# A change to a kernel

A Trainium2 kernel in raw Bass. Each change is traced through the code before it is run; then its result is given, and at the end why.

## The inputs

From the reference program:

~~~python
D_MODEL = 1024
BATCH = 1
SEQ = 512
DEPTH = 2
GRID_W = 64
CTX_LEN = 256
HEAD_DIM = 64
MIX_WIDTH = D_MODEL
ATT_WIDTH = MIX_WIDTH // 2
RET_WIDTH = MIX_WIDTH // 4
FOURIER_WIDTH = MIX_WIDTH - ATT_WIDTH - RET_WIDTH
ATT_Q_HEADS = ATT_WIDTH // HEAD_DIM
ATT_KV_HEADS = ATT_Q_HEADS // 4
ATT_GROUP = ATT_Q_HEADS // ATT_KV_HEADS
KV_WIDTH = ATT_KV_HEADS * HEAD_DIM
WINDOW = 128
BLOCK = 128
RET_HEADS = RET_WIDTH // HEAD_DIM
RET_CHUNK = 128
FOURIER_GROUPS = 4
FOURIER_DIM = FOURIER_WIDTH // FOURIER_GROUPS
PROJ_SIZES = (ATT_WIDTH, KV_WIDTH, KV_WIDTH, RET_WIDTH, RET_WIDTH, RET_WIDTH, RET_WIDTH, RET_WIDTH, FOURIER_WIDTH)
PROJ_WIDTH = ATT_WIDTH + 2 * KV_WIDTH + 5 * RET_WIDTH + FOURIER_WIDTH
D_FF = 4 * D_MODEL
N_MOD = 6
ROPE_BASE = 10000.0
EPS = 1e-6
NEG_INF = -1e30
kernel_name = 'hybrid_parallel_heads_dit_block'
_drawn_inputs = setup_inputs
def setup_inputs(seed: int = 0) -> dict:
    key = jax.random.key(seed)
    ks = jax.random.split(key, 20)
    f32 = jnp.float32
    def nrm(k, shape, scale):
        return jax.random.normal(k, shape, f32) * scale
    base_logit = jnp.asarray(np.log(2.0 ** (5 + np.arange(RET_HEADS)) - 1.0), f32)
    return {
        'x': nrm(ks[0], (BATCH, SEQ, D_MODEL), 1.0),
        'c': nrm(ks[1], (BATCH, D_MODEL), 1.0),
        'ctx': nrm(ks[2], (BATCH, CTX_LEN, D_MODEL), 1.0),
        'c_ctx': nrm(ks[3], (D_MODEL,), 1.0),
        'w_mod': nrm(ks[4], (DEPTH, D_MODEL, N_MOD * D_MODEL), 0.5 * D_MODEL ** -0.5),
        'b_mod': nrm(ks[5], (DEPTH, N_MOD * D_MODEL), 0.01),
        'norm1_g': 1.0 + nrm(ks[6], (DEPTH, D_MODEL), 0.01),
        'norm2_g': 1.0 + nrm(ks[7], (DEPTH, D_MODEL), 0.01),
        'w_in': nrm(ks[8], (DEPTH, D_MODEL, PROJ_WIDTH), D_MODEL ** -0.5),
        'w_out': nrm(ks[9], (DEPTH, MIX_WIDTH, D_MODEL), MIX_WIDTH ** -0.5),
        'q_norm_g': 1.0 + nrm(ks[10], (DEPTH, HEAD_DIM), 0.01),
        'k_norm_g': 1.0 + nrm(ks[11], (DEPTH, HEAD_DIM), 0.01),
        'attn_sink': nrm(ks[12], (DEPTH, ATT_Q_HEADS), 0.5),
        'ret_decay_logit': base_logit[None, None, :] + nrm(ks[13], (DEPTH, 2, RET_HEADS), 0.1),
        'ret_gn_g': 1.0 + nrm(ks[14], (DEPTH, RET_WIDTH), 0.01),
        'fourier_w': nrm(ks[15], (DEPTH, FOURIER_GROUPS, FOURIER_DIM, FOURIER_DIM), FOURIER_DIM ** -0.5),
        'w_ff1': nrm(ks[16], (DEPTH, D_MODEL, D_FF), D_MODEL ** -0.5),
        'w_ff2': nrm(ks[17], (DEPTH, D_FF, D_MODEL), D_FF ** -0.5),
    }
def setup_inputs(seed=0):
    import zlib
    import numpy as np
    out = dict(_drawn_inputs(seed))
    spreads = {}
    factors = {'norm1_g': 8.0,
     'norm2_g': 8.0,
     'q_norm_g': 8.0,
     'k_norm_g': 8.0,
     'attn_sink': 8.0,
     'ret_gn_g': 8.0}
    for name, (base, spread) in spreads.items():
        noise = np.random.default_rng([zlib.crc32(name.encode()), seed]).standard_normal(out[name].shape)
        drawn = base * np.exp(spread * noise) if base else spread * noise
        out[name] = jnp.asarray(drawn.astype(out[name].dtype))
    for name, factor in factors.items():
        out[name] = (out[name] * factor).astype(out[name].dtype)
    return out
~~~

## The kernel

This version passes the check below. Parts that the changes do not touch are left out, as marked.

~~~python
import concourse.bass as bass
from concourse import mybir
from contextlib import ExitStack
P = 128
D, DEPTH, LAT, CTX = 1024, 2, 512, 256
KT = D // P
NT, NL = (LAT + CTX) // P, LAT // P
COLS = LAT + CTX
HD = 64
FL, FC = LAT // 2 + 1, CTX // 2 + 1
GROUPS = [(0, 512), (512, 512), (1024, 512), (1536, 512), (2048, 256)]
DFF = 4096
CHUNK = 4
NCHUNK = DFF // P // CHUNK
UE = 1024
UP, UO, UF = 18, 8, 64
TAIL = 12
BASE = [0, UP + UO + UF + TAIL]
# ... lines 19 to 25 stand in the diff
WARM = 8
T_ID, T_ROPE = 0, 128
T_TMP = T_ROPE + NL * 256
TMP_DPOS, TMP_DNEG, TMP_MPOS, TMP_MNEG, TMP_C, TMP_S, TMP_IDX, TMP_XI = 0, 128, 256, 384, 512, 640, 768, 772
TMP_W = TMP_XI + 2 * P
T_MASK = T_TMP + TMP_W
TABLE = T_MASK + 2 * 5 * P
def proj_tiles(layer):
    out = []
    for g, (_, n) in enumerate(GROUPS):
        for t in range(NT):
            if layer == DEPTH - 1 and t >= NL and g in (0, 3, 4):
                continue
            out.append((g, t, 256 if (layer == DEPTH - 1 and t >= NL and g == 1) else n))
    return out
def build(nc, a):
# ... lines 42 to 46 left out
    def overlay(*plans):
        got = []
        for n, plan in enumerate(plans):
            inner = ExitStack()
            target = stack if n == len(plans) - 1 else inner
            got.append([target.enter_context(nc.sbuf_tensor(*p)) for p in plan])
            inner.close()
        return got
    X = sb("X", [P, KT, COLS])
# ... lines 56 to 64 stand in the diff
        [("Hhi", [P, 2, CHUNK, COLS], f32r), ("Hlo", [P, 2, CHUNK, COLS], f32r), ("tmpt", [P, 1536], fp32)],
        [("Shi", [P, STASH, UE], f32r), ("Slo", [P, STASH, UE], f32r)],
# ... lines 67 to 74 stand in the diff
        [("skip_qT", [P, 4, COLS], fp32), ("skip_kT", [P, COLS], fp32), ("masks", [P, 2, 5 * P], fp32)],
        [("qT", [P, 4, COLS], fp32), ("kT", [P, COLS], fp32), ("rqT", [P, 2, COLS], fp32), ("rkT", [P, 2, COLS], fp32)])
    raw = sb("raw", [P, 2, UE])
    (qs,), (W3,), (modraw,) = overlay([("qs", [P, 2, 2, 4, P], f32r)], [("W3", [P, 2, UE], f32r)], [("modraw", [P, 2, UE], fp32)])
    Whi = sb("Whi", [P, 2, UE], f32r)
    Wlo = sb("Wlo", [P, 2, UE], f32r)
    raw3 = macc[:, :, :].rearrange("p a b -> p (a b)")
    raws = [raw[:, 0, :], raw[:, 1, :], raw3]
    whis = [Whi[:, 0, :], Whi[:, 1, :], W3[:, 0, :]]
    wlos = [Wlo[:, 0, :], Wlo[:, 1, :], W3[:, 1, :]]
# ... lines 85 to 87 left out
    warm = sb("warm", [P, 1])
# ... lines 89 to 109 left out
    ssq = sb("ssq", [P, NT, 10])
# ... lines 111 to 117 left out
    epst = sb("epst", [P, 1])
# ... lines 119 to 124 left out
    ps6, ps7 = pb("ps6", 512), pb("ps7", 512)
    tokbank = [psA[:, 0:512], psA[:, 512:1024], psB[:, 0:512], psB[:, 512:1024], psS[:, 0:512], psS[:, 512:1024]]
    names = """consts_in late_in xa_in xb_in third_hi third_lo mid_step dft_in row_copied row_turned tmp_in stored rows_T par_ready csil_ready mod_pe mod_first mod_used mod_step modp_ready mod_red mod_evac xT_ready x_ready
        stat_sq stat_done sq_sum rt_sqrt rstd_ready rb_ready dve a_full a_hi a_lo_even a_lo_odd hi_done lo_done unit_done proj_ready p_ready qk_var qk_sqrt
        q_ready k_ready rq_ready rk_ready tr_ready tr_evac za_evac zb_evac zc_evac y_ready y_hi y_lo
# ... lines 130 to 136 stand in the diff
    modat_in = [stack.enter_context(nc.semaphore(f"modat_in{i}")) for i in range(NSA)]
    modst_in = [stack.enter_context(nc.semaphore(f"modst_in{i}")) for i in range(NST)]
    evac_index, n = {}, 0
    for l in range(DEPTH):
        for g, t, _ in proj_tiles(l):
# ... lines 142 to 144 left out
    CW = [COLS, LAT]
    LATENT, CONTEXT, BOTH = (0, LAT), (LAT, COLS), (0, COLS)
# ... lines 147 to 149 left out
    LIN_FF = [16, LIN[1] + 8]
    RES = [0, 88]
    RES_FF = [16, RES[1] + 8]
    HID = [0, 36]
# ... lines 154 to 168 left out
    ITEMS = []
# ... lines 170 to 209 left out
    def kl_at(g):
        return klk[:, 3 * g:3 * g + 3, 256:512]
    NST_E = 2 * (NT - 1)
    Q_TR = [TR_FIRST[l] + TT[l] + 3 for l in range(DEPTH)]
    def norm_at(j):
        return (Tb, Ab)[j // 2 % 2][:, j % 2, :]
    OUT_PARTS = ((0, 3), (3, 6), (6, 7), (7, 8))
# ... lines 217 to 223 stand in the diff
        return S[a_lo_name(j)], 4 * n + j // 2 + 1
    TAIL0 = UP + UO + 64
    THIRD = BASE[1] + UP + UO + 2
    def in_tail(u):
        return TAIL0 <= u < BASE[1]
# ... lines 229 to 275 left out
    def _(sp):
        def w_load(u, slot, dst, src, first):
            if not first:
                sp.wait_ge(S["lo_done"], (slot_before(u) if isinstance(u, int) else u - 2) + 1)
            sp.dma_start(dst, src).then_inc(raw_in[slot], 16)
# ... lines 281 to 285 left out
        r2 = lambda slot: raw[:, slot, :].rearrange("p (k n) -> p k n", k=2)
# ... lines 287 to 290 left out
        def proj_src(l, u):
            g, part = u // 4, u % 4
            c0, n = GROUPS[g]
            k = 2 if n == 512 else 4
            v = a["w_in"][l].rearrange("(k p) n -> p k n", p=P)
            return v[:, part * k:(part + 1) * k, c0:c0 + n]
# ... lines 297 to 300 left out
        def tmp_load(l):
# ... lines 302 to 304 left out
            sp.dma_start(tmpt[:, 0:TMP_W], a["table"][:, T_TMP:T_MASK]).then_inc(S["tmp_in"], 16)
# ... lines 306 to 310 left out
        sp.dma_start(rows[0:96, 0, :], a["b_mod"].rearrange("l (t p) -> (l t) p", p=P)).then_inc(con, 16)
        for i, nme in enumerate(("norm1_g", "norm2_g")):
            sp.dma_start(rows[16 * i:16 * i + 16, 1, :], a[nme].rearrange("l (t p) -> (l t) p", p=P)).then_inc(con, 16)
        sp.dma_start(rows[32:40, 1, :], a["c"].rearrange("o (t p) -> (o t) p", p=P)).then_inc(con, 16)
        sp.dma_start(rows[40:48, 1, :], a["c_ctx"].rearrange("(t p) -> t p", p=P)).then_inc(con, 16)
        def first_mod(i):
            if i >= NST:
                before = i - NST
                sp.wait_ge(S[("mod_first", "mod_pe")[before % 2]], before // 2 + 1)
            w = 8 * (1 - i % 2) + i // 2
            sp.dma_start(modst[:, i % NST, :].rearrange("p (k n) -> p k n", k=2), mod_src(0, w // 4, w % 4)).then_inc(modst_in[i % NST], 16)
        def x_load(half, sem):
            for t in range(NT):
                rows_ = a["x"][0, t * P:(t + 1) * P] if t < NL else a["ctx"][0, (t - NL) * P:(t - NL + 1) * P]
                sp.dma_start(Xin[:, t, half * 512:half * 512 + 512], rows_[:, half * 512:half * 512 + 512]).then_inc(S[sem], 16)
        for i in range(16):
            first_mod(i)
            if i == 2:
# ... lines 329 to 336 stand in the diff
        sp.dma_start(dlog[:, :, :], a["ret_decay_logit"].rearrange("l a h -> l (a h)").partition_broadcast(P)).then_inc(late_, 16)
        tmp_load(0)
        def beside(w):
            m_load(w, w % 2, m2(w % 2), mod_src(0, w // 4, w % 4))
        def amid(i):
# ... lines 342 to 345 left out
            sp.dma_start(modat[:, i % NSA, :].rearrange("p (k n) -> p k n", k=2), mod_src(0, 7 + i // 4, i % 4)).then_inc(modat_in[i % NSA], 16)
# ... lines 347 to 349 left out
        for l in range(DEPTH):
            u0 = BASE[l]
            for u in range(UP):
                dst = (r2 if u < 16 else r4)((u0 + u) % 2)
                if u0 + u >= 2:
                    w_load(u0 + u, (u0 + u) % 2, dst, proj_src(l, u), False)
# ... lines 356 to 370 left out
            for u in range(2, UO):
                if u == 3:
                    sp.wait_ge(S["xq_ready"], 2 * (l * NT + TT[l]))
                    sp.wait_ge(S["sc_ready"], l * NT + TT[l])
                    for i in (0, 1):
                        sp.dma_start(masks[:, i, :], a["table"][:, T_MASK + i * 5 * P:T_MASK + (i + 1) * 5 * P]).then_inc(S[("mask_even", "mask_odd")[i]], 16)
# ... lines 377 to 389 left out
            def half(c, mod):
# ... lines 391 to 421 left out
            for i, (w, c, k) in enumerate(last):
                u = uf + 60 + i
                x = raws[slot_of(u)]
                if u == TAIL0:
                    sp.wait_ge(S["mod_evac"], 24)
# ... lines 427 to 430 left out
        for m0, m1 in OUT_PARTS:
            sp.wait_ge(S["out_a"], m1)
            sp.dma_start(a["out"][0].rearrange("(t p) d -> p t d", p=P)[:, :, m0 * P:m1 * P], outs[:, :, m0 * P:m1 * P]).then_inc(S["stored"], 16)
        sp.wait_ge(S["stored"], 16 * len(OUT_PARTS))
    @blk.gpsimd
    def _(pool):
        nc.gpsimd.memset(WCS[:, :, :, :], 0.0).then_inc(S["pool_init"], 1)
        nc.gpsimd.memset(ones[:, :], 1.0).then_inc(S["pool_init"], 1)
        nc.gpsimd.memset(epst[:, :], EPS).then_inc(S["pool_init"], 1)
        nc.gpsimd.memset(SD[:, :, :, :, :], 0.0).then_inc(S["sd_zero"], 1)
        def low_parts(u0, u1):
            with pool.Fori(u0 // 2, u1 // 2) as i:
                for s in range(2):
                    pool.wait_ge(S["hi_done"], i * 2 + s + 1)
                    nc.gpsimd.tensor_tensor(Wlo[:, s, :], raw[:, s, :], Whi[:, s, :], ALU.subtract).then_inc(S["lo_done"], 1)
        def low_part(u):
            pool.wait_ge(S["hi_done"], u + 1)
            nc.gpsimd.tensor_tensor(Wlo[:, u % 2, :], raw[:, u % 2, :], Whi[:, u % 2, :], ALU.subtract).then_inc(S["lo_done"], 1)
        steps = [0, 0]
        def rotate(v, t, ready, out_sem):
# ... lines 451 to 461 left out
            nc.gpsimd.tensor_tensor(v, tmp[:, 0:256], tmp[:, 256:512], ALU.add).then_inc(out_sem, 1)
        def norm(n):
            c0, c1 = NORMS[n][2]
            for j in range(1, KT, 2):
                pool.wait_ge(S["a_hi"], 8 * n + j + 1)
                nc.gpsimd.tensor_tensor(Alo[:, j, c0:c1], norm_at(j)[:, c0:c1], Ahi[:, j, c0:c1], ALU.subtract).then_inc(S["a_lo_odd"], 1)
        def mid(i):
# ... lines 469 to 472 left out
            x = [src[:, kk * MCH:(kk + 1) * MCH].unsqueeze(1).to_broadcast([P, 2, MCH]) for kk in range(2)]
            col = [csil[:, 2 * part + kk, :].unsqueeze(2).to_broadcast([P, 2, MCH]) for kk in range(2)]
            steps[1] += 1
            nc.gpsimd.tensor_tensor(acc if part == 0 else macc[:, :, :], x[0], col[0], ALU.mult).then_inc(S["mid_step"], 1)
            pool.wait_ge(S["mid_step"], steps[1])
            if part:
                steps[1] += 1
                nc.gpsimd.tensor_tensor(acc, acc, macc[:, :, :], ALU.add).then_inc(S["mid_step"], 1)
                pool.wait_ge(S["mid_step"], steps[1])
            nc.gpsimd.tensor_tensor(macc[:, :, :], x[1], col[1], ALU.mult).then_inc(S["mod_step"], 3)
            pool.wait_ge(S["mod_step"], wd * 3 + 3)
            nc.gpsimd.tensor_tensor(acc, acc, macc[:, :, :], ALU.add).then_inc(S["mod_used"], 1)
        def low_stash(i):
            if i == 0:
                pool.wait_ge(S["mod_used"], MID + 8 - MOD0)
            if i == NSA:
                pool.wait_ge(S["modp_ready"], 7)
# ... lines 490 to 495 stand in the diff
                norm(0)
                low_parts(2, 10)
                pool.wait_ge(S["late_in"], 48)
                for i in range(8):
# ... lines 500 to 502 left out
                    rotate(Pk[:, i % 4, 256:512] if i < 4 else Pr[:, i % 4, 0:256], i % 4, evac_index[0, 1 if i < 4 else 2, i % 4],
# ... lines 504 to 508 left out
            pool.wait_ge(S["unit_done"], UP * (l + 1))
# ... lines 510 to 534 left out
            nc.gpsimd.memset(klk[:, :, 256:512].bitcast(fp32), 0.0).then_inc(S["kl_zero"], 1)
            pool.wait_ge(S["kl_zero"], l + 1)
            for g in range(2):
# ... lines 538 to 541 left out
                nc.gpsimd.tensor_tensor(kl_at(g)[q], thirds(kT[q, :]), thirds(kh[q, g, :]), ALU.subtract).then_inc(S["kl_ready"], 1)
            pool.wait_ge(S["kl_ready"], 2 * l + 2)
            for t in range(TT[l]):
# ... lines 545 to 554 left out
                nc.gpsimd.tensor_tensor(sum_at(t), cent_at(t)[:, 0:256], cent_at(t)[:, 256:512], ALU.add).then_inc(S["ro_ready"], 1)
            uf = BASE[l] + UP + UO
            if l == 0:
# ... lines 558 to 568 left out
                for u in range(uf + 60, BASE[1] + 2):
                    pool.wait_ge(S["hi_done"], u + 1)
                    i = slot_of(u)
                    nc.gpsimd.tensor_tensor(wlos[i], raws[i], whis[i], ALU.subtract).then_inc(S["lo_done"], 1)
            else:
# ... lines 574 to 577 left out
                pool.wait_ge(S["hi_done"], THIRD + 1)
                nc.gpsimd.memset(spare[:, 0:1], 0.0).then_inc(S["lo_done"], 1)
# ... lines 580 to 583 left out
    def _(act):
        def hi(slot, round_, sem, value):
# ... lines 586 to 588 left out
            nc.scalar.activation(whis[slot], raws[slot], ACT.Copy).then_inc(S["hi_done"], 1)
        def hi_static(u):
            if u < UNITS:
                sem, value = unit_through(slot_before(u)) if u >= 2 else (None, 0)
                if u == TAIL0:
                    sem, value = "mod_used", MOD1 + 48 - MOD0
                hi(slot_of(u), raw_count(u) - 1, sem, value)
        act_count = [0]
        def link(ins):
            ins.then_inc(S["act"], 1)
            act_count[0] += 1
            act.wait_ge(S["act"], act_count[0])
        def hi_stash(i):
# ... lines 602 to 606 left out
            nc.scalar.activation(Shi[:, i, :], raw[:, u % 2, :], ACT.Copy).then_inc(S["hi_done"], 1)
        def stat_squares(n, m, ready, value):
# ... lines 609 to 614 left out
            nc.scalar.activation(sqb[:, m % 2, c0:c1], X[:, m, c0:c1], ACT.Square).then_inc(S["stat_sq"], 1)
        def norm_root(n):
            t0, t1 = NORMS[n][2][0] // P, NORMS[n][2][1] // P
            act.wait_ge(S["stat_done"], n + 1)
            sums = psS[:, t0:t1] if n else ssq[:, :, 0]
            nc.scalar.activation(rstd[:, 0, t0:t1], sums, ACT.Sqrt, scale=1.0 / D, bias=epst[:, 0:1]).then_inc(S["rt_sqrt"], 1)
        def norm_hi(n, k):
# ... lines 622 to 627 left out
            last.then_inc(S["a_hi"], 1)
# ... lines 629 to 632 left out
        def prep(l):
            act.wait_ge(S["prep_lg"], 4 * l + 1)
            link(nc.scalar.activation(lgt[:, 1, 0:8], lgt[:, 0, 0:8], ACT.Exp, scale=-1.0))
            nc.scalar.activation(lgt[:, 2, 0:8], lgt[:, 1, 0:8], ACT.Ln, bias=1.0).then_inc(S["prep_e"], 1)
        def qk_root(l):
            act.wait_ge(S["qk_var"], l + 1)
            nc.scalar.activation(srt[:, :, :], ssq[:, :, :], ACT.Sqrt).then_inc(S["qk_sqrt"], 1)
        def prep_tables(l):
# ... lines 641 to 643 left out
            for d in range(2):
                dist = tmpt[:, (TMP_DPOS, TMP_DNEG)[d]:(TMP_DPOS, TMP_DNEG)[d] + P]
                for h in range(4):
                    nc.scalar.activation(decay[:, d, HPOS[h], :], dist, ACT.Exp, scale=lgt[:, 3, 4 * d + h:4 * d + h + 1]).then_inc(S["prep_act"], 1)
                nc.scalar.activation(ZE[:, d, :], lg[:, 4 * d:4 * d + 4], ACT.Exp, scale=tmpt[:, TMP_IDX + d:TMP_IDX + d + 1]).then_inc(S["prep_act"], 1)
                for q in range(2):
# ... lines 650 to 692 stand in the diff
                if last_of_group:
                    g = u // 4
                    if g == 4:
                        act.wait_ge(S["prep_dm"], 2 * l + 2)
                    for j, (gg, t, w) in enumerate(tiles):
                        if gg != g:
                            continue
                        sem, value = proj_signal(l, g, t)
                        act.wait_ge(S[sem], value)
                        dst, src = PG[g][:, t, 0:w], tokbank[t][:, 0:w]
# ... lines 703 to 708 left out
                        else:
                            nc.scalar.activation(dst, src, ACT.Silu if g == 3 else ACT.Copy).then_inc(S["p_ready"], 1)
# ... lines 711 to 736 left out
            def key_hi(g):
                for half_ in range(2):
                    nc.scalar.activation(kh[64 * half_:64 * half_ + 64, g, :], kT[64 * g:64 * g + 64, :], ACT.Copy).then_inc(S["kq_hi"], 1)
# ... lines 740 to 745 left out
            if l == 0:
                act.wait_ge(S["mod_used"], DFT_FIRST[0] + NL + 1 - MOD0)
                for s in range(2):
                    zc = psS[:, s * 512:(s + 1) * 512].rearrange("p (a b) -> p a b", a=2)
                    nc.scalar.activation(Zc[:, s, :, 0:FC], zc[:, :, 0:FC], ACT.Copy)
                    nc.scalar.activation(Zc[:, s, :, FC:CTX], zc[:, :, CTX - FC:0:-1], ACT.Copy, scale=1.0 - 2 * s).then_inc(S["zc_evac"], 1)
            key_hi(1)
            def query_hi(b):
                if b >= 2:
                    act.wait_ge(S["s_ready"], ITEM_FIRST[l] + 8 * (b - 1))
                for g in range(2):
                    q = slice(64 * g, 64 * g + 64)
                    nc.scalar.activation(qs[q, b % 2, g, :, :], qT[q, :, b * P:(b + 1) * P], ACT.Copy).then_inc(S["qb_hi"], 1)
            n_items = 8 * TT[l]
            if l == 0:
                act.wait_ge(S["y_ready"], 1)
                nc.scalar.activation(Ahi[:, 6:8, LAT:COLS], psB[:, 0:512].rearrange("p (a b) -> p a b", a=2), ACT.Copy).then_inc(S["y_hi"], 1)
            query_hi(0)
            def y_high(c):
                act.wait_ge(S["y_ready"], 2 * l + 2 + c)
                nc.scalar.activation(Ahi[:, 6 + c, 0:LAT], psS[:, c * 512:c * 512 + 512], ACT.Copy).then_inc(S["y_hi"], 1)
            def retention(s):
                if 1 <= s < TT[l] + 1:
# ... lines 769 to 772 left out
                    nc.scalar.activation(sq_at(t), psS[:, (t % 2) * 512:(t % 2) * 512 + 512], ACT.Square, scale=HD ** -0.5).then_inc(S["g_sq"], 1)
                    act.wait_ge(S["g_var"], r + 1)
                    nc.scalar.activation(gst[:, t % 3, 2, :], gst[:, t % 3, 1, :], ACT.Sqrt, bias=epst[:, 0:1]).then_inc(S["g_sqrt"], 1)
                if 3 <= s < TT[l] + 3:
                    t, r = s - 3, l * NT + s - 3
                    act.wait_ge(S["rT_ready"], r + 1)
                    nc.scalar.activation(Ahi[:, 4:6, t * P:(t + 1) * P], (ps6, ps7)[t % 2][:, 0:256].rearrange("p (a b) -> p a b", a=2), ACT.Copy).then_inc(S["rT_hi"], 1)
            def attention(s):
                if 2 <= s < n_items + 2:
# ... lines 782 to 786 left out
                    nc.scalar.activation(PTs[:, it % 2, 0:w], psS[:, 0:w], ACT.Copy).then_inc(S["pt_evac"], 1)
                if s < n_items:
                    it = ITEM_FIRST[l] + s
                    _, b, h, k = ITEMS[it]
# ... lines 791 to 795 left out
                    nc.scalar.activation(Pb[:, it % 2, 0:w], pair[it % 2][:, 0:w], ACT.Exp, bias=nm[:, q, h:h + 1],
                                         scale=-1.0, accum_out=den[:, q, h:h + 1]).then_inc(S["s_exp"], 1)
# ... lines 798 to 802 left out
                if s >= 12 and (s - 12) % 8 == 0 and (s - 12) // 8 < TT[l]:
                    b = (s - 12) // 8
                    act.wait_ge(S["aoT_ready"], l * NT + b + 1)
                    nc.scalar.activation(Ahi[:, 0:4, b * P:(b + 1) * P], (ps6, ps7)[b % 2][:, :].rearrange("p (a b) -> p a b", a=4), ACT.Copy).then_inc(S["aoT_hi"], 1)
# ... lines 807 to 816 left out
            def relu(f, hpar, p, k, value, span, at=0, later=False):
                c0, c1 = span
                act.wait_ge(S["lin_ready"], value)
                nc.scalar.activation(Tb[:, k % 2, c0:c1], pair[p][:, at + c0:at + c1], ACT.Relu).then_inc(S["relu_done"], 1)
                if not later:
                    hidden_hi(f, hpar, k, span)
            def hidden_hi(f, hpar, k, span):
                c0, c1 = span
                act.wait_ge(S["h_full"], f + 1)
                nc.scalar.activation(Hhi[:, hpar, k, c0:c1], Ab[:, k % 2, c0:c1], ACT.Copy).then_inc(S["h_hi"], 1)
            first, lin, hid = (0, CW[l]) if l else LATENT, LIN_FF[l], HID[l]
# ... lines 828 to 877 left out
            def half(c, par):
# ... lines 879 to 914 left out
    def _(dve):
        V = nc.vector
        counts = {"rq_ready": NL, "rk_ready": NL}
        def link(ins, sem="dve"):
            counts[sem] = counts.get(sem, 0) + 1
            ins.then_inc(S[sem], 1)
            dve.wait_ge(S[sem], counts[sem])
        def bc(ap, axis, shape):
            return ap.unsqueeze(axis).to_broadcast(shape)
        def mod_op(used, w, wd, part, src, acc, kk, s):
# ... lines 925 to 934 left out
            else:
                ins = V.scalar_tensor_tensor(out=acc[:, s, :], in0=src[:, kk * MCH:(kk + 1) * MCH], scalar=col,
# ... lines 937 to 942 left out
        def mod_unit_lat(used, w, wd, part, src, acc):
# ... lines 944 to 946 left out
            else:
                dve.wait_ge(used, w)
                ins = V.scalar_tensor_tensor(out=acc[:, 0, :], in0=src[:, 0:MCH], scalar=col[:, 0], in1=acc[:, 0, :], op0=ALU.mult, op1=ALU.add)
# ... lines 950 to 953 left out
        def mod_reduce(l, chunk, g, streams=2, banks=(ps6[:, :], ps7[:, :])):
            dve.wait_ge(S["modp_ready"], g + 1)
            for s in range(streams):
                V.tensor_reduce(modT[:, l, bass.ds(chunk * 4, 4), s], banks[s].rearrange("p (t k) -> p t k", t=4),
                                axis=AX, op=ALU.add).then_inc(S["mod_red"], 3 - streams)
            dve.wait_ge(S["mod_red"], g * 2 + 2)
            V.tensor_tensor(modT[:, l, bass.ds(chunk * 4, 4), 0:streams], modT[:, l, bass.ds(chunk * 4, 4), 0:streams],
                            bc(bmodT[:, l, bass.ds(chunk * 4, 4)], 2, [P, 4, streams]), ALU.add).then_inc(S["mod_evac"], 1)
# ... lines 962 to 969 left out
        def norm_low(n, j):
            l, k, span = NORMS[n]
            dve.wait_ge(S["a_hi"], 8 * n + j + 1)
# ... lines 973 to 976 left out
        def norm_full(n, j):
# ... lines 978 to 980 left out
            if j >= 4 and j % 2:
                dve.wait_ge(*a_lo(n, j - 4))
# ... lines 983 to 997 left out
        def sq_add(n, m):
# ... lines 999 to 1002 left out
            V.tensor_tensor(sq_sums[:, c0:c1], sqb[:, 0, c0:c1] if m == 1 else sq_sums[:, c0:c1], sqb[:, m % 2, c0:c1], ALU.add).then_inc(S["sq_sum"], 1)
# ... lines 1004 to 1035 left out
        dve.wait_ge(S["pool_init"], 3)
        dve.wait_ge(S["rows_T"], 2)
        link(V.tensor_copy(bmodT[:, :, :].rearrange("p a b -> p (a b)"), ps7[:, 0:96]), "par_ready")
        link(V.tensor_copy(parT[:, :], ps7[:, 96:144]), "par_ready")
        dve.wait_ge(S["csil_ready"], 1)
        maccs = [macc[:, :, :], Tb[:, :, 0:MCH]]
        def start(i):
            dve.wait_ge(modst_in[2 * i % NST], 16 * (2 * i // NST + 1))
            mod_unit(S["mod_first"], i, i, i % 4, modst[:, 2 * i % NST, :], (macc[:, :, :], Ab[:, :, 0:MCH])[i // 4])
        def shifts(c):
            dve.wait_ge(S["row_turned"], c + 1)
            V.tensor_tensor(modT[:, 0, 4 * c:4 * c + 4, :], psS[:, 512 * c:512 * c + 8].rearrange("p (t s) -> p t s", t=4),
                            bc(bmodT[:, 0, 4 * c:4 * c + 4], 2, [P, 4, 2]), ALU.add).then_inc(S["mod_evac"], 1)
        for i in range(6):
            start(i)
        mod_reduce(0, 2, 0)
        shifts(0)
        start(6)
        norm_root(0)
# ... lines 1055 to 1063 stand in the diff
        gain(0, 0, 4, 8)
        for j in range(2, KT):
            norm_full(0, j)
        dve.wait_ge(S["late_in"], 48)
        link(V.tensor_scalar(nsink[:, :, :], sinkb[:, :, :], -1.0, None, ALU.mult))
        def resid(l, chunk, m, p, value, span):
            dve.wait_ge(S["lin_ready"], value)
            for c0, c1, s in columns_of(span):
                last = V.scalar_tensor_tensor(out=X[:, m, c0:c1], in0=pair[p][:, c0:c1], scalar=modT[:, l, 8 * chunk + m, s:s + 1],
                                              in1=X[:, m, c0:c1], op0=ALU.mult, op1=ALU.add)
# ... lines 1074 to 1078 left out
        for l in range(DEPTH):
# ... lines 1080 to 1082 left out
            def rotate(v, nh, C, Sn, r, out_sem):
# ... lines 1084 to 1092 left out
                link(V.tensor_tensor(v, scr[:, 1, 0:n], scr[:, 2, 0:n], ALU.add), out_sem)
# ... lines 1094 to 1109 left out
            def qk(t):
                for v, nh, c0, i, sem in ((Pq[:, t, :], 8, 0, 0, "q_ready"), (Pk[:, t, 0:P], 2, 8, 1, "k_ready")):
# ... lines 1112 to 1117 left out
                    else:
                        link(V.tensor_tensor(v3, v3, bc(qkg[:, i, :], 1, [P, nh, HD]), ALU.mult), sem)
# ... lines 1120 to 1138 left out
            for u in range(2, UP):
                if l == 0:
                    if u in (8, 12, 16):
                        mod_reduce(0, u // 4 + 2, u // 4)
                    if u == 4:
                        dve.wait_ge(*a_lo(0, KT - 1))
# ... lines 1145 to 1169 left out
            def y_low(c):
                dve.wait_ge(S["y_hi"], 2 * l + 2 + c)
                V.tensor_tensor(Alo[:, 6 + c, 0:LAT], psS[:, c * 512:c * 512 + 512], Ahi[:, 6 + c, 0:LAT], ALU.subtract).then_inc(S["y_lo"], 1)
            def y_context():
                dve.wait_ge(S["y_hi"], 1)
                V.tensor_tensor(Alo[:, 6:8, LAT:COLS], psB[:, 0:512].rearrange("p (a b) -> p a b", a=2), Ahi[:, 6:8, LAT:COLS], ALU.subtract).then_inc(S["y_lo"], 1)
            def query_lo(b, g):
                dve.wait_ge(S["qb_hi"], 2 * (l * NT + b) + g + 1)
                q, across = slice(64 * g, 64 * g + 64), slice(64 - 64 * g, 128 - 64 * g)
                V.tensor_tensor(qs[across, b % 2, g, :, :], qT[q, :, b * P:(b + 1) * P], qs[q, b % 2, g, :, :], ALU.subtract).then_inc(S["qb_lo"], 1)
            n_items = 8 * TT[l]
            def retention(s):
# ... lines 1182 to 1193 left out
                if 1 <= s < TT[l] + 1:
# ... lines 1195 to 1200 left out
                    V.tensor_tensor(cent_at(t), psS[:, (t % 2) * 512:(t % 2) * 512 + 512], Pg[:, t, :], ALU.mult).then_inc(S["g_cent"], 1)
# ... lines 1202 to 1212 left out
            def attention(s):
# ... lines 1214 to 1223 left out
                if s < n_items:
                    it = ITEM_FIRST[l] + s
                    _, b, h, k = ITEMS[it]
# ... lines 1227 to 1230 left out
                    V.tensor_tensor_reduce(out=pair[it % 2][:, 0:w], in0=pair[it % 2][:, 0:w], in1=mask_of(b), scale=-HD ** -0.5,
                                           scalar=nsink[:, l, h:h + 1], op0=ALU.add, op1=ALU.min,
                                           accum_out=nm[:, b % 2, h:h + 1]).then_inc(S["s_max"], 1)
# ... lines 1234 to 1309 left out
            def half(c, par, streams, span=(0, CW[l])):
# ... lines 1311 to 1342 left out
            if l == 0:
# ... lines 1344 to 1349 left out
                dve.wait_ge(S["mod_evac"], 24)
# ... lines 1351 to 1379 left out
    def _(pe):
        mm = nc.tensor.matmul
# ... lines 1382 to 1392 left out
        def token_sums(n, squares, first, last_):
            ts = token_tiles(n)
# ... lines 1395 to 1402 left out
        def stats_last(n):
            pe.wait_ge(S["stat_sq"], 8 * n)
            token_sums(n, sqb[:, 1], False, True).then_inc(S["stat_done"], 1)
# ... lines 1406 to 1408 left out
        def spread(n):
            pe.wait_ge(S["rstd_ready"], n + 1)
            for t in token_tiles(n):
                last = tr(ps6[:, t * P:(t + 1) * P] if t < NL else ps7[:, (t - NL) * P:(t - NL + 1) * P], rstd[:, 1, t:t + 1].to_broadcast([P, P]))
            last.then_inc(S["rb_ready"], 1)
# ... lines 1414 to 1430 left out
        tr(ps7[:, 0:96], rows[0:96, 0, :], 96).then_inc(S["rows_T"], 1)
        tr(ps7[:, 96:144], rows[0:48, 1, :], 48).then_inc(S["rows_T"], 1)
        pe.wait_ge(S["csil_ready"], 1)
        maccs = [macc[:, :, :], Tb[:, :, 0:MCH]]
        def first_mod(i):
            c, part, slot = i // 4, i % 4, (2 * i + 1) % NST
            pe.wait_ge(modst_in[slot], 16 * ((2 * i + 1) // NST + 1))
# ... lines 1438 to 1441 left out
        def turn_row(c):
            pe.wait_ge(S["row_copied"], c + 1)
            for t in range(4):
                last = tr(psS[:, 512 * c + 2 * t:512 * c + 2 * t + 2], mod_row[:, t * P:(t + 1) * P], 2)
            last.then_inc(S["row_turned"], 1)
        def x_turn(m):
            if m == 0:
                pe.wait_ge(S["xa_in"], 16 * NT)
            if m == 4:
                pe.wait_ge(S["xb_in"], 16 * NT)
            if m >= 2:
                pe.wait_ge(S["x_ready"], m - 1)
            for t in range(NT):
                last = tr(pair[m % 2][:, t * P:(t + 1) * P], Xin[:, t, m * P:(m + 1) * P])
            last.then_inc(S["xT_ready"], 1)
        for i in range(4):
            first_mod(i)
            x_turn(2 * i)
            x_turn(2 * i + 1)
# ... lines 1461 to 1469 stand in the diff
        for l in range(DEPTH):
            u0, uf = BASE[l], BASE[l] + UP + UO
# ... lines 1472 to 1478 stand in the diff
                part = u % 4
                parts = 4 if n == 512 else 2
                uu = u0 + u
# ... lines 1482 to 1489 stand in the diff
                        stats(4)
                    if part == 0 and g > 0:
                        prev = max(gg for gg, tt, _ in tiles if tt == t and gg < g) if any(tt == t and gg < g for gg, tt, _ in tiles) else None
                        if prev is not None:
                            pe.wait_ge(S["p_ready"], evac_index[l, prev, t])
                    for kk in range(nk):
                        k = part * nk + kk
                        if t == 0 and g == 0:
                            pe.wait_ge(*a_lo(3 * l, k))
                        if l and t == NL and g == 1:
                            pe.wait_ge(*a_lo(4, k))
# ... lines 1501 to 1504 left out
                        ah, al = Ahi[:, k, t * P:(t + 1) * P], Alo[:, k, t * P:(t + 1) * P]
                        wh, wl = Whi[:, uu % 2, cs], Wlo[:, uu % 2, cs]
                        first, fin = part == 0 and kk == 0, part == parts - 1 and kk == nk - 1
                        out = tokbank[t][:, 0:w]
                        mm(out, ah, wh, start=first, stop=False)
                        mm(out, ah, wl, start=False, stop=False)
                        last = mm(out, al, wh, start=False, stop=fin)
                    if t == here[-1][0]:
                        last.then_inc(S["unit_done"], 1)
# ... lines 1514 to 1519 left out
                for c in ([u // 4 + 3] if l == 0 and u in (7, 11, 15) else []):
                    pe.wait_ge(S["prep_wd"], 2)
                    pe.wait_ge(S["mod_evac"], c)
                    mod_sums(S["mod_used"], 4 * c + 3 - MOD0, 4 * c - 5, maccs[c % 2])
            pe.wait_ge(S["p_ready"], max(v for (ll, _, _), v in evac_index.items() if ll == l))
# ... lines 1525 to 1558 left out
            if l == 0:
                pe.wait_ge(S["mod_evac"], 7)
# ... lines 1561 to 1638 left out
            def attention(s):
# ... lines 1640 to 1642 left out
                if s < n_items:
                    it = ITEM_FIRST[l] + s
                    _, b, h, k = ITEMS[it]
# ... lines 1646 to 1677 left out
                if 3 <= s < n_items + 3:
                    it = ITEM_FIRST[l] + s - 3
                    _, b, h, k = ITEMS[it]
# ... lines 1681 to 1703 left out
            def tile(dst, weights, offs, hi_, lo_, span, opens=True, closes=True):
                for c0, c1, _ in reversed(columns_of(span)):
                    for i, off in enumerate(offs):
                        wh, wl = weights[0][:, off:off + P], weights[1][:, off:off + P]
                        first, fin = opens and i == 0, closes and i == len(offs) - 1
# ... lines 1709 to 1806 left out
            def half(c, par, streams, span=rows_all):
# ... lines 1808 to 1897 left out
    before, after = np.where(k >= q, 0.0, -1e30), np.where(k <= q, 0.0, -1e30)
# ... lines 1899 to 1949 left out
~~~

## The check

Each version is built for the chip and then run in the instruction-level simulator with its race detector on. The run must end, and the outputs must be finite and agree with the reference within bounds. A version can fail by a data race, a semaphore race, a deadlock, NaN or inf, wrong values, a read of memory that it has not written, or a refusal by the build. The simulator fills memory that was never written with NaN and refuses most reads of bytes that still belong to an earlier tile. The race detector takes semaphore waits and drains, with what follows from them, as order. Queue order serves between TensorE's matmuls and transposes, except in the row-tile case below; on another engine it does not order a compute instruction's write after an earlier compute instruction's read, whatever the distance. It also counts as data races, when nothing orders them, two engines on one PSUM bank and 32-partition quadrant, reads included; two matmuls from different row tiles of one tiling mode into one bank and quadrant; and two Pool instructions in which different Q7 cores both read or both write the same 16 partitions, the cores being counted from each operand's start partition. A wait on an engine's compute instruction covers its earlier compute instructions. Most reads of SBUF or PSUM bytes last written under another tensor's name are refused, padding included.

## Change 1, to the kernel above

~~~diff
--- before.py
+++ after.py
@@ -19,7 +19,7 @@
 UNITS = 2 * (UP + UO + UF) + TAIL
 NMOD = 48
 MCH = 512
-NST = 5
+NST = 6
 NSA = 4
 STASH = 6
 EPS = 1e-6
@@ -56,9 +56,8 @@
     (rs,), (Ahi, Alo) = overlay(
         [("ret_scratch", [P, 24, 512], fp32)],
         [("Ahi", [P, KT, COLS], f32r), ("Alo", [P, KT, COLS], f32r)])
-    (Xin, rows, modst), (Zc,), (Pb, PTs, AO, klk, modat, matt, kh), (Hhi, Hlo, tmpt), (Shi, Slo), (Pq, Pk, Pr, Pg, Pu) = overlay(
-        [("Xin", [P, NT, D], fp32), ("rows", [P, 2, P], fp32),
-         ("modst", [P, NST, UE], fp32)],
+    (Xin, modst), (Zc,), (Pb, PTs, AO, klk, modat, matt, kh), (Hhi, Hlo, tmpt), (Shi, Slo), (Pq, Pk, Pr, Pg, Pu) = overlay(
+        [("Xin", [P, NT, D], fp32), ("modst", [P, NST, UE], fp32)],
         [("Zc", [P, 2, 2, CTX], fp32)],
         [("Pb", [P, 2, 640], fp32), ("PTs", [P, 2, 640], fp32), ("AO", [P, 512], fp32), ("klk", [P, NT, 512], f32r),
          ("modat", [P, NSA, UE], fp32), ("matt", [P, 2, 2, MCH], fp32), ("kh", [P, 2, COLS], f32r)],
@@ -67,8 +66,8 @@
         [("Pq", [P, NT, 512], fp32), ("Pk", [P, NT, 512], fp32), ("Pr", [P, NT, 512], fp32),
          ("Pg", [P, NT, 512], fp32), ("Pu", [P, NT, 256], fp32)])
     PG = [Pq, Pk, Pr, Pg, Pu]
-    (Tb, Ab, sqb, _, macc), (outs,), (_, _, scr), (_, _, masks), (qT, kT, rqT, rkT) = overlay(
-        [("Tb", [P, 2, COLS], fp32), ("Ab", [P, 2, COLS], fp32), ("sqb", [P, 2, COLS], fp32), ("skip_scr", [P, COLS], fp32),
+    (Tb, Ab, sqb, rows, _, macc), (outs,), (_, _, scr), (_, _, masks), (qT, kT, rqT, rkT) = overlay(
+        [("Tb", [P, 2, COLS], fp32), ("Ab", [P, 2, COLS], fp32), ("sqb", [P, 2, COLS], fp32), ("rows", [P, 2, P], fp32), ("skip_scr", [P, COLS - 2 * P], fp32),
          ("macc", [P, 2, 512], fp32)],
         [("outs", [P, NL, D], fp32)],
         [("skip_q", [P, 4, COLS], fp32), ("skip_k", [P, COLS], fp32), ("scr", [P, 3, 512], fp32)],
@@ -130,7 +129,7 @@
         kz_ready kv_ready st_ready sc_ready md_ready sd_zero xq_ready gg_ready rot_step ret_ready g_cent g_sq g_gate g_var g_sqrt g_inv v_sum v_ready ro_ready rT_ready rT_hi rT_lo
         kq_hi kl_ready kl_zero qb_hi qb_lo s_ready s_max s_exp pt_ready pt_evac pv_ready es_in es_out ao_ready aoT_ready aoT_hi aoT_lo
         lin_ready relu_done h_full h_hi h_lo resid_done prep_lg prep_e prep_act prep_w prep_wd prep_dm out_T out_a
-        act pool_init mask_even mask_odd""".split()
+        act x_squared pool_init mask_even mask_odd""".split()
     S = {n: stack.enter_context(nc.semaphore(n)) for n in names}
     raw_in = [stack.enter_context(nc.semaphore(f"raw_in{i}")) for i in range(3)]
     mod_in = [stack.enter_context(nc.semaphore(f"mod_in{i}")) for i in range(2)]
@@ -217,7 +216,7 @@
     out_banks = [psS[:, 0:512], psS[:, 512:1024], ps6[:, :], ps7[:, :]]
     sq_sums = Ab[:, 0, :]
     sq_flat = sqb[:, :, :].rearrange("p a b -> p (a b)")
-    sq_junk, mod_row = sq_flat[:, 0:D], sq_flat[0:2, D:D + MCH]
+    sq_junk, mod_row = sq_flat[:, 0:D // 2], sq_flat[0:2, D:D + MCH]
     def a_lo_name(j):
         return ("a_lo_even", "a_lo_odd")[j % 2]
     def a_lo(n, j):
@@ -329,8 +328,8 @@
                 x_load(0, "xa_in")
             if i == 4:
                 x_load(1, "xb_in")
-            if i in (11, 13):
-                w_load(i // 2 - 5, i // 2 - 5, r2(i // 2 - 5), proj_src(0, i // 2 - 5), True)
+        for u in range(2):
+            w_load(u, u, r2(u), proj_src(0, u), True)
         late_ = S["late_in"]
         sp.dma_start(rope[:, :, :, :].rearrange("p a b c -> p (a b c)"), a["table"][:, T_ROPE:T_TMP]).then_inc(late_, 16)
         sp.dma_start(sinkb[:, :, :], a["attn_sink"].partition_broadcast(P)).then_inc(late_, 16)
@@ -490,6 +489,9 @@
             u = UP + 2 + i
             pool.wait_ge(S["hi_done"], u + 1)
             nc.gpsimd.tensor_tensor(Slo[:, i, :], raw[:, u % 2, :], Shi[:, i, :], ALU.subtract).then_inc(S["lo_done"], 1)
+        pool.wait_ge(S["x_squared"], 2 * NT)
+        nc.gpsimd.tensor_tensor(ssq[:, :, 0:1], ssq[:, :, 0:1], ssq[:, :, 1:2], ALU.add).then_inc(S["stat_done"], 1)
+        pool.wait_ge(*a_lo(0, 0))
         low_parts(0, 2)
         for l in range(DEPTH):
             if l == 0:
@@ -650,43 +652,51 @@
                     nc.scalar.activation(XQ[:, d, q, :], tmpt[:, TMP_XI + d * P:TMP_XI + (d + 1) * P], ACT.Exp, scale=lgp[:, d, q:q + 1]).then_inc(S["prep_act"], 1)
             nc.scalar.activation(CD[:, :, :], lgp[:, :, :], ACT.Exp, scale=float(P)).then_inc(S["prep_act"], 1)
         act.wait_ge(S["pool_init"], 3)
-        nc.scalar.activation(warm[:, :], epst[:, :], ACT.Silu)
+        link(nc.scalar.activation(warm[:, :], epst[:, :], ACT.Silu))
         act.wait_ge(S["par_ready"], 2)
         nc.scalar.activation(csil[:, :, :], parT[:, 32:48].rearrange("p (s k) -> p k s", s=2), ACT.Silu).then_inc(S["csil_ready"], 1)
+        link(nc.scalar.activation(warm[:, :], epst[:, :], ACT.Sqrt))
         def x_copy(m):
             act.wait_ge(S["xT_ready"], m + 1)
             nc.scalar.activation(X[:, m, :], pair[m % 2][:, 0:COLS], ACT.Copy).then_inc(S["x_ready"], 1)
-        def x_square(t):
+        def x_square(t, half):
             if t == 0:
-                act.wait_ge(S["xa_in"], 16 * NT)
-                act.wait_ge(S["xb_in"], 16 * NT)
-            link(nc.scalar.activation(sq_junk, Xin[:, t, :], ACT.Square, accum_out=ssq[:, t, 0:1]))
+                act.wait_ge(S[("xa_in", "xb_in")[half]], 16 * NT)
+            nc.scalar.activation(sq_junk, Xin[:, t, half * 512:half * 512 + 512], ACT.Square, accum_out=ssq[:, t, half:half + 1]).then_inc(S["x_squared"], 1)
+            act.wait_ge(S["x_squared"], half * NT + t + 1)
         def row_copy(c):
             act.wait_ge(S["mod_pe"], 4 * c + 4)
             if c:
                 act.wait_ge(S["row_turned"], c)
             nc.scalar.activation(mod_row, psS[0:2, 512 * c:512 * c + 512], ACT.Copy).then_inc(S["row_copied"], 1)
-        for m in range(5):
+        for m in range(2):
             x_copy(m)
-        x_square(0)
+        for t in range(2):
+            x_square(t, 0)
+        for m in range(2, 4):
+            x_copy(m)
+        for t in range(2, NT):
+            x_square(t, 0)
+        x_copy(4)
+        x_square(0, 1)
         x_copy(5)
-        x_square(1)
+        x_square(1, 1)
         row_copy(0)
         x_copy(6)
-        x_square(2)
+        x_square(2, 1)
         x_copy(7)
         for t in (3, 4, 5):
-            x_square(t)
-        nc.scalar.activation(warm[:, :], epst[:, :], ACT.Sqrt).then_inc(S["stat_done"], 1)
+            x_square(t, 1)
         norm_root(0)
+        row_copy(1)
         hi_static(0)
-        hi_static(1)
-        row_copy(1)
         for l in range(DEPTH):
             u0, uf = BASE[l], BASE[l] + UP + UO
             if l == 0:
                 for k in range(KT):
                     norm_hi(0, k)
+                    if k == 1:
+                        hi_static(1)
             tiles = proj_tiles(l)
             for u in range(UP):
                 last_of_group = (u % 4 == 3) if u < 16 else (u == 17)
@@ -1055,9 +1065,9 @@
         start(7)
         dve.wait_ge(S["mod_evac"], 2)
         gain(0, 0, 0, 4)
-        shifts(1)
         dve.wait_ge(S["x_ready"], KT)
         norm_full(0, 0)
+        shifts(1)
         norm_full(0, 1)
         mod_reduce(0, 3, 1, 2, (psS[:, 0:512], psS[:, 512:1024]))
         dve.wait_ge(S["mod_evac"], 4)
@@ -1461,9 +1471,10 @@
         turn_row(0)
         mod_sums(S["mod_first"], 3, 3, macc)
         for i in range(4, 8):
+            if i == 7:
+                pe.wait_ge(S["mod_evac"], 2)
+                spread(0)
             first_mod(i)
-        pe.wait_ge(S["mod_evac"], 2)
-        spread(0)
         turn_row(1)
         pe.wait_ge(S["mod_evac"], 3)
         mod_sums(S["mod_first"], 7, 7, Ab, 2, (psS[:, 0:512], psS[:, 512:1024]))
@@ -1472,7 +1483,33 @@
             tiles = proj_tiles(l)
             if l:
                 pe.wait_ge(S["prep_wd"], 4)
+            def first_unit():
+                ts = range(NT)
+                def products(k, x, w, t, first=False):
+                    c = (Ahi, Alo)[x][:, k, t * P:(t + 1) * P]
+                    return mm(tokbank[t], c, (Whi, Wlo)[w][:, 0, k * 512:(k + 1) * 512], start=first, stop=False)
+                pe.wait_ge(S["hi_done"], 1)
+                pe.wait_ge(*a_lo(0, 0))
+                for t in ts:
+                    if t == NL:
+                        pe.wait_ge(S["mod_evac"], 4)
+                    products(0, 0, 0, t, True)
+                    products(0, 1, 0, t)
+                pe.wait_ge(S["lo_done"], 1)
+                for t in ts:
+                    products(0, 0, 1, t)
+                pe.wait_ge(S["a_hi"], 2)
+                for t in ts:
+                    products(1, 0, 0, t)
+                    products(1, 0, 1, t)
+                pe.wait_ge(*a_lo(0, 1))
+                for t in ts:
+                    last = products(1, 1, 0, t)
+                last.then_inc(S["unit_done"], 1)
             for u in range(UP):
+                if l == 0 and u == 0:
+                    first_unit()
+                    continue
                 g = u // 4
                 n = GROUPS[g][1]
                 nk = 2 if n == 512 else 4
@@ -1482,8 +1519,6 @@
                 pe.wait_ge(S["lo_done"], uu + 1)
                 here = [(t, w) for gg, t, w in tiles if gg == g]
                 for t, w in here:
-                    if l == 0 and u == 0 and t == NL:
-                        pe.wait_ge(S["mod_evac"], 4)
                     if l and u == 0 and t == 1:
                         pe.wait_ge(S["resid_done"], RES[1])
                     if l and u == 0 and t == 2:
~~~

### Trace

1. Hunks in order.
- `NST` goes 5 to 6: a modst slot and a semaphore more.
- `rows` leaves the Xin plan for the gap after `sqb`; `skip_scr` shrinks.
- Semaphore `x_squared` is added.
- `sq_junk` is halved to 512 columns.
- SP issues the loads of units 0 and 1 after all sixteen first_mod loads.
- Pool adds the two `ssq` halves, increments `stat_done`, then waits on `a_lo(0, 0)` before `low_parts(0, 2)`.
- ACT: squares come in halves, both `warm` writes are linked, `row_copy(1)` and `hi_static(1)` move.
- DVE: `shifts(1)` follows `norm_full(0, 0)`.
- PE: `spread(0)` precedes `first_mod(7)`; `first_unit` replaces l=0, u=0, and the old `mod_evac` 4 wait is removed.

2. Space. Xin is 24576 bytes and modst 6*4096 = 24576, so the plan is 49152. The last plan is 4*12288 + 6144 = 55296, so the first stays inside it. Does the longer modst reach `tmpt`, which `tmp_load(0)` fills early? Hhi and Hlo take 24576 each, so tmpt starts at 49152, exactly modst's end. No shared byte.

3. `rows`. Tb, Ab and sqb end at 18432. rows is 18432..19456, the skip has 512*4 = 2048 bytes, and macc stays at 21504. Those bytes later carry scr (15360..21504), masks and rqT. rows is read only by the two PE transposes that increment `rows_T`. DVE waits `rows_T` 2 at its start, and ACT waits `par_ready` 2, which follows. SP's masks load waits `xq_ready` and `sc_ready`, which come long after. The DMA writes use the same tensor name. Partitions 0..47 of rows[:, 1] are filled by 32 + 8 + 8 rows. Closed.

4. modst slots. Load i waits for load i-6. Load 6: before=0, `mod_first` 1, which is start(0), the reader of slot 0. Load 11: before=5, odd, `mod_pe` 3, which is PE's first_mod(2), the reader of slot 5. Load 15: before=9, `mod_pe` 5, first_mod(4), slot 9%6 = 3. Consumers: start(3) uses slot 0 and waits 16*(6//6+1) = 32; PE first_mod(7) uses slot 15%6 = 3 and waits 16*(15//6+1) = 48, its third load. DVE takes slots 0, 2, 4 and PE 1, 3, 5. Each slot's previous DMA was awaited in full by its reader, so the increments of two DMAs cannot mix. The Trainium skill's DMA page asks for just such a wait for the full count per slot in flight.

5. Slots 0..5 underlie Pr and Pg. ACT writes these in the evacuations of groups 2 and 3, after units whose operands depend on all DVE norms. Those follow start(7) on DVE, whose mod_first 8 PE awaits in `mod_sums(S["mod_first"], 7, 7, ...)`. PE's reads are covered by mod_pe 8 in `row_copy(1)`. Ordered.

6. Squares. x_squared values: half 0, t=0..5 wait 1..6; half 1 waits 7..12. The issue order on ACT is (0,0), (1,0), then 2..5 of half 0, then 0,1,2 and 3,4,5 of half 1, which matches `half * NT + t + 1`. Every write of sq_junk is completed before the next. sq_flat 0:512 and mod_row 1024:1536 are disjoint. Xin halves: half 0 waits xa_in 96 at t=0 and half 1 waits xb_in 96 at t=0, so later t are covered. The ssq sum is column 0 plus column 1, both written before Pool's wait for 12.

7. Can `stat_done` be met by another increment? PE's stats come only after layer work that depends on norm 0, so the first increment is Pool's. `norm_root(0)` on ACT waits 1 and reads `ssq[:, :, 0]`. DVE's later ssq writes for qk come behind the first norm, and so behind that ACT read and Pool's sum. Pool's operands are fp32 SBUF from partition 0, legal, no PSUM. Both `warm` writes are linked, and each link awaits its own count.

8. Cycle check at the start. PE: first_mod(0..3) mixed with x_turn(0..7). x_turn(m) needs x_ready m-1. ACT's squares between copies wait only on DMAs and on their own `x_squared` counts. x_turn(4) needs xb_in, issued by SP after load 4, with no wait before load 6. row_copy(0) needs mod_pe 4, which first_mod(3) gives before x_turn(6); x_copy(5) comes before it and needs x_turn(5). No cycle. SP load 7 needs mod_pe 1. Fine.

9. spread(0) now precedes first_mod(7). It needs rstd_ready 1: DVE norm_root(0) after start(6), whose load 12 waits mod_first 4. It also needs ACT norm_root(0), before row_copy(1), and Pool's sum after x_squared 12. None needs mod_pe 8. start(7) needs load 14; load 13 waits mod_pe 4, load 14 mod_first 5. Then first_mod(7) gives mod_pe 8, ACT row_copy(1) (row_turned 1 is already given), PE turn_row(1), DVE shifts(1), mod_evac 3, PE mod_sums.

Would the old ACT order, with hi_static first, have mattered? Now row_copy(1) precedes hi_static(0), and SP's raw loads stand behind the waits for mod_first 5 in load 14 and mod_pe 5 in load 15. No cycle.

10. PSUM for those. spread writes ps6 and ps7 after mod_evac 2, and mod_reduce(0, 2, 0), the reader of ps6 and ps7, gave value 1. norm_full(0, 0) reads what spread wrote, while PE works in psS. shifts(1) reads psS 512:520 after row_turned 2, and PE's next psS write waits mod_evac 3. `row_copy(1)` finished before turn_row(1).
shifts(1) fills modT columns 4..7; norm_full(0, 0) and (0, 1) use none of these. Ab is overwritten by norm_full(0, 2) only after mod_evac 4, after mod_sums read it; Tb takes norms 0 and 1. The moved shift is harmless.

11. ACT and Pool. ACT: hi_static(0), norm_hi 0, norm_hi 1, hi_static(1), norm_hi 2. Pool waits a_lo(0,0), then hi_done 1 and 2, then norm(0), j=1. Does DVE need Pool before it gives a_lo(0,0)? norm_low(0,0) must precede norm_full(0,4), which overwrites Tb[:, 0], and the first wait on Pool's odd part is norm_full(0,5) on a_lo(0,1). The call line of norm_low is left out, but nothing printed reverses this. The a_lo_even increment needs a_hi 1, before hi_static(1). No cycle.

12. first_unit. Terms: hi0·Whi (start), lo0·Whi, hi0·Wlo, hi1·Whi, hi1·Wlo, lo1·Whi, six per bank, the same as the old loop for kk=0,1. Weight columns k*512 match r2. One start per bank over the whole 512 columns; the six tokbanks are separate 2 KiB banks. Later units add with start=False.

Waits: Whi slot 0 hi_done 1; Wlo slot 0 lo_done 1 before its first use; Ahi[0] via a_lo(0,0), which follows a_hi 1; Ahi[1] a_hi 2; Alo[1] a_lo(0,1). psA and psB were last read by x_copy, and DVE waited x_ready 8 before the norm behind a_lo(0,0). psS at t=4 waits mod_evac 4, the replacement for the removed line, and t=5 follows in queue. unit_done rises once, on the last matmul, and earlier ones are covered.

13. `continue` also skips the tail of the unit body, lines left out after unit_done. The printed tail acts on u 7, 11, 15 only. Whether an unseen line concerned u=0 cannot be read.

14. Two semaphores are added. The lists of them are printed, and they stay under the 256 on the core, of which some are reserved.

15. Weighing. The riskiest new access is the Pool sum on `ssq` between ACT's accumulator writes and ACT's square root. `x_squared` 12 closes one side and `stat_done` 1 the other. The riskiest reordering, PE's spread before first_mod(7), closes because row_copy(1) sits after norm_root(0). No fault was found; the forecast is a pass, with the residue in the skipped tail and the norm_low call site.

Verdict before the run: it passes the check (chance of passing: 85 in 100).

### Result

The version passed the check. It also gave the right result on a Trainium2 chip.

## Why change 1 passed

A near version failed with a data race:

~~~text
RaceCondition: Single-core race (core 0)
WRITE(tmpt) without proper synchronization with prior op WRITE(modst) that updates modst_in5 to 32, but this WRITE only waited on modst_in5 >= 16. Both are SDMA packets (numbered per (queue, engine) ring, over the whole run, in the order their producers registered them): prior is packets on HWDGE queue of SP (qSPDynamicHW) engines 0,1,2,3,4,5,6,7,8,9,10,11,12,13,14,15 (#30 on engine 0); current is packets on HWDGE queue of SP (qSPDynamicHW) engines 0,1,2,3,4,5,6,7,8,9,10,11,12,13,14,15 (#42 on engine 0): same ring (engine 0), but no packet from #30 up to (not including) #42 carries DMB or WB,  [cut]
[cut]
~~~

From that version to this one:

~~~diff
--- before.py
+++ after.py
@@ -20,5 +20,5 @@
 NMOD = 48
 MCH = 512
-NST = 7
+NST = 6
 NSA = 4
 STASH = 6
@@ -57,7 +57,6 @@
         [("ret_scratch", [P, 24, 512], fp32)],
         [("Ahi", [P, KT, COLS], f32r), ("Alo", [P, KT, COLS], f32r)])
-    (Xin, rows, modst), (Zc,), (Pb, PTs, AO, klk, modat, matt, kh), (Hhi, Hlo, tmpt), (Shi, Slo), (Pq, Pk, Pr, Pg, Pu) = overlay(
-        [("Xin", [P, NT, D], fp32), ("rows", [P, 2, P], fp32),
-         ("modst", [P, NST, UE], fp32)],
+    (Xin, modst), (Zc,), (Pb, PTs, AO, klk, modat, matt, kh), (Hhi, Hlo, tmpt), (Shi, Slo), (Pq, Pk, Pr, Pg, Pu) = overlay(
+        [("Xin", [P, NT, D], fp32), ("modst", [P, NST, UE], fp32)],
         [("Zc", [P, 2, 2, CTX], fp32)],
         [("Pb", [P, 2, 640], fp32), ("PTs", [P, 2, 640], fp32), ("AO", [P, 512], fp32), ("klk", [P, NT, 512], f32r),
@@ -68,6 +67,6 @@
          ("Pg", [P, NT, 512], fp32), ("Pu", [P, NT, 256], fp32)])
     PG = [Pq, Pk, Pr, Pg, Pu]
-    (Tb, Ab, sqb, _, macc), (outs,), (_, _, scr), (_, _, masks), (qT, kT, rqT, rkT) = overlay(
-        [("Tb", [P, 2, COLS], fp32), ("Ab", [P, 2, COLS], fp32), ("sqb", [P, 2, COLS], fp32), ("skip_scr", [P, COLS], fp32),
+    (Tb, Ab, sqb, rows, _, macc), (outs,), (_, _, scr), (_, _, masks), (qT, kT, rqT, rkT) = overlay(
+        [("Tb", [P, 2, COLS], fp32), ("Ab", [P, 2, COLS], fp32), ("sqb", [P, 2, COLS], fp32), ("rows", [P, 2, P], fp32), ("skip_scr", [P, COLS - 2 * P], fp32),
          ("macc", [P, 2, 512], fp32)],
         [("outs", [P, NL, D], fp32)],
~~~

The break could most easily come where `modst` grows towards `tmpt`. SP issues `tmp_load(0)` right after the first loads, and nothing shown makes it wait for the last `modst` DMAs to land.

In this version `Xin` takes 24576 bytes and `modst`, with `NST = 6`, another 24576. It ends at 49152, where `tmpt` begins after `Hhi` and `Hlo` of 24576 each. `[("Xin", [P, NT, D], fp32), ("modst", [P, NST, UE], fp32)]` keeps them apart.

The near version had `NST = 7` and `rows` (1024 bytes) in front. Slot 5 then lay at 46080..50176 and slot 6 at 50176..54272. `tmpt[:, 0:TMP_W]` is 4112 bytes, 49152..53264, so it covered the end of slot 5 and most of slot 6. Load 12 (12 % 7 = 5) raises `modst_in5` to 32. Its own wait, `mod_pe` 3, implies only the 16 of load 5. That is the pair in the message.

The deciding rule is in the message and in the Trainium skill's DMA page: the writes of two DMAs on one queue or ring are not ordered by it; a wait for the earlier one's full completion count orders them. Six slots with `rows` still in front would end at 50176 (not run), past the start of `tmpt`, so moving `rows` beside `sqb` counts too. The old kernel's five slots ended at 46080.

The trace in hindsight. The forecast was right. Step 2 decided it: it asked whether the longer `modst` reaches `tmpt` and found that one ends and the other begins at 49152. The overlap that it ruled out is the fault of the near version. Step 3 closed the new place of `rows` at 18432..19456, below `macc` at 21504, and step 4 the slot waits. Step 11 rested on the unprinted call of `norm_low`, step 13 on the skipped tail of unit 0, and step 7 in part on unprinted calls of `stats`. The pass settles these doubts for the simulator's check, and the chip run gave the right result. Step 15 ranked the `ssq` sum as the riskiest access, though the `modst` end had no byte to spare.

To carry over. When a staging ring in an overlaid buffer gains slots or its plan loses a tensor, add up in bytes where it ends and compare that with every tensor of the later plans that a DMA fills early. A shared queue does not order the two DMAs.
